# A change to a kernel

A Trainium2 kernel in raw Bass. Each change is traced through the code before it is run; then its result is given, and at the end why.

## The inputs

From the reference program:

~~~python
D_MODEL = 1024
BATCH = 1
SEQ = 1024
DEPTH = 1
GRID_W = 64
CTX_LEN = 256
D_MIX = 1024
D_FOURIER = 256
N_FOURIER_GROUPS = 4
FOURIER_GROUP = D_FOURIER // N_FOURIER_GROUPS
HEAD_DIM = 64
N_NA_HEADS = 12
D_NA = N_NA_HEADS * HEAD_DIM
NA_ROWS_MAX = 8
NA_COLS = 16
ROPE_THETA = 10000.0
N_GROUPS = 4
EXPERTS_PER_GROUP = 8
N_EXPERTS = N_GROUPS * EXPERTS_PER_GROUP
TOP_K = 2
D_EXPERT = 512
MOE_BLOCK = 128
N_MOD = 6
D_IN_PROJ = D_FOURIER + 3 * D_NA
EPS = 1e-6
kernel_name = "hymba_fnet_natten_hmoe_dit"
_drawn_inputs = setup_inputs
def setup_inputs(seed: int = 0) -> dict:
    key = jax.random.key(seed)
    ks = jax.random.split(key, 20)
    f32 = jnp.float32
    nrm = lambda k, shape, s: jax.random.normal(k, shape, f32) * s
    return {
        "x": nrm(ks[0], (BATCH, SEQ, D_MODEL), 1.0),
        "c": nrm(ks[1], (BATCH, D_MODEL), 1.0),
        "ctx": nrm(ks[2], (BATCH, CTX_LEN, D_MODEL), 1.0),
        "c_ctx": nrm(ks[3], (D_MODEL,), 1.0),
        "w_ada": nrm(ks[4], (DEPTH, D_MODEL, N_MOD * D_MODEL), 0.5 * D_MODEL ** -0.5),
        "b_ada": nrm(ks[5], (DEPTH, N_MOD * D_MODEL), 0.02),
        "g_norm1": 1.0 + nrm(ks[6], (DEPTH, D_MODEL), 0.05),
        "w_in": nrm(ks[7], (DEPTH, D_MODEL, D_IN_PROJ), D_MODEL ** -0.5),
        "w_fmix": nrm(ks[8], (DEPTH, D_FOURIER, D_FOURIER), D_FOURIER ** -0.5),
        "rpb": nrm(ks[9], (DEPTH, N_NA_HEADS, 2 * NA_ROWS_MAX - 1, 2 * NA_COLS - 1), 0.2),
        "g_out": 1.0 + nrm(ks[10], (DEPTH, D_MIX), 0.05),
        "w_out": nrm(ks[11], (DEPTH, D_MIX, D_MODEL), D_MIX ** -0.5),
        "g_norm2": 1.0 + nrm(ks[12], (DEPTH, D_MODEL), 0.05),
        "w_router_group": nrm(ks[13], (DEPTH, D_MODEL, N_GROUPS), D_MODEL ** -0.5),
        "w_router_expert": nrm(ks[14], (DEPTH, D_MODEL, N_EXPERTS), D_MODEL ** -0.5),
        "w_gate": nrm(ks[15], (DEPTH, N_EXPERTS, D_MODEL, D_EXPERT), D_MODEL ** -0.5),
        "w_up": nrm(ks[16], (DEPTH, N_EXPERTS, D_MODEL, D_EXPERT), D_MODEL ** -0.5),
        "w_down": nrm(ks[17], (DEPTH, N_EXPERTS, D_EXPERT, D_MODEL), D_EXPERT ** -0.5),
        "g_final": 1.0 + nrm(ks[18], (D_MODEL,), 0.05),
    }
def setup_inputs(seed=0):
    import zlib
    import numpy as np
    out = dict(_drawn_inputs(seed))
    spreads = {}
    factors = {'g_norm1': 3.441, 'rpb': 3.594, 'g_out': 3.268, 'g_norm2': 2.883}
    for name, (base, spread) in spreads.items():
        noise = np.random.default_rng([zlib.crc32(name.encode()), seed]).standard_normal(out[name].shape)
        drawn = base * np.exp(spread * noise) if base else spread * noise
        out[name] = __import__('jax').numpy.asarray(drawn.astype(out[name].dtype))
    for name, factor in factors.items():
        out[name] = (out[name] * factor).astype(out[name].dtype)
    return out
~~~

## The kernel

This version passes the check below. Parts that the changes do not touch are left out, as marked.

~~~python
from contextlib import ExitStack
import numpy as np
import concourse.bass as bass
from concourse import mybir
F32 = mybir.dt.float32
F32R = mybir.dt.float32r
BF16 = mybir.dt.bfloat16
I32 = mybir.dt.int32
ALU = mybir.AluOpType
ACT = mybir.ActivationFunctionType
AX = mybir.AxisListType
P = 128
D = 1024
KD = D // P
N = 1024
NT = N // P
L = 256
GW = 64
HD = 64
NH = 12
HP = NH // 2
DF = 256
DN = NH * HD
# ... lines 24 to 34 left out
LOC = max(max(n) for n in NEAR)
KEYS = LOC + L
# ... lines 37 to 39 left out
QUAD = 32
GROUPS = P // QUAD
BLOCKS = 3
CAP = BLOCKS * QUAD
SLICE = D // GROUPS
ES = DE // GROUPS
OVB = (2 * N) // (CAP + 1)
RC = 241
# ... lines 48 to 53 stand in the diff
WO_FIRST = 20
LISTED = 27
AWAKE_HEADS, AWAKE_SCORES = 16, 12
AWAKE_COLUMNS, AWAKE_TOKENS = 5, 20
AWAKE_SUMS, AWAKE_MIX, AWAKE_CHOICE, AWAKE_RANK, AWAKE_LIST, AWAKE_ROWS = 4, 3, 14, 12, 24, 30
DIRECT, SUMMED = (0, 2, 4, 7), (1, 3, 5, 6)
EARLY_CHOICE = 5
# ... lines 61 to 63 left out
    def __init__(self, engine, sem, base=0):
        self.engine, self.sem, self.base, self.n = engine, sem, base, 0
# ... lines 66 to 80 left out
        self.before, self.route_c = d["before"], d["route_c"]
class Mem:
    def __init__(self, nc, stack):
        self.nc, self.stack = nc, stack
    def sb(self, name, shape, dt=F32):
        return self.stack.enter_context(self.nc.sbuf_tensor(name, shape, dt))
    def ps(self, name, shape, dt=F32):
        return self.stack.enter_context(self.nc.psum_tensor(name, shape, dt))
    def sem(self, name):
        return self.stack.enter_context(self.nc.semaphore(name))
def halves_of(x):
    return x.rearrange("p (c n) -> p c n", c=2)
def first_tiles(nc, m, a, s):
    with ExitStack() as stack:
        t = Mem(nc, stack)
# ... lines 96 to 99 left out
        part = t.sb("part", [P, 2, KD])
# ... lines 101 to 243 left out
def load_pair(sp, a, s, hp):
    sp.dma_start(s.heads[hp % 2], a.qk_rows[hp]).then_inc(s.qk_in[hp % 2], 16)
def near_keys(i):
    half, j = tile_order()[i]
# ... lines 248 to 257 left out
def project(nc, m, a, s):
# ... lines 259 to 261 left out
    with ExitStack() as stack:
# ... lines 263 to 274 left out
        acc = [s.home[:, b * D:(b + 1) * D] for b in range(2)]
# ... lines 276 to 280 left out
        half, quarter = N // 2, N // 4
# ... lines 282 to 325 left out
        with nc.Block(no_gpsimd_drain=True) as block:
            @block.sync
            def _(sp):
# ... lines 329 to 337 left out
                def store_keys(p):
                    sp.wait_ge(moved, FIRST[QC0 + p + 1] - FIRST[1])
                    sp.dma_start(a.qk_rows[p][:, 3 * N:3 * N + L], kcon[p % 2]).then_inc(context_out[p % 2], 16)
# ... lines 341 to 378 left out
                sp.wait_ge(plain_out, 16 * HP)
                for w in range(2):
                    sp.wait_ge(turned_out[w], 16 * HP)
                    sp.wait_ge(context_out[w], 16 * (HP // 2))
# ... lines 383 to 388 left out
            def _(pool):
# ... lines 390 to 400 left out
                for i in range(2):
                    pool.memset(s.first_bias[i][:, LOC:LOC + L], 0.0).then_inc(folded[0], 1)
                pool.wait_ge(folded[0], FOLDS + 2)
            @block.scalar
            def _(act):
# ... lines 406 to 450 left out
                def key(p, g):
                    m = FIRST[QC0 + p] + 2 + g
                    act.wait_ge(done, m + 1)
                    if g == 2:
# ... lines 455 to 458 left out
                        act.activation(kcon[p % 2], p_a[m % 3][:, 0:L], ACT.Copy).then_inc(moved, 1)
# ... lines 460 to 538 left out
                act.wait_ge(roped[1], HP)
# ... lines 540 to 545 left out
            def _(dve):
# ... lines 547 to 559 left out
                def lows(g, halves=(0, 1)):
                    for r in halves:
                        part = (slice(None), slice(4 * r, 4 * r + 4), slice(g * 256, (g + 1) * 256))
                        dve.wait_ge(x_high, 2 * g + r + 1)
                        dve.tensor_tensor(s.x_low[part], s.mod[:, 4 * r:4 * r + 4, :], s.x_high[part], ALU.subtract).then_inc(x_low, 1)
# ... lines 565 to 672 left out
            def _(pe):
# ... lines 674 to 700 left out
                def part(c, k, x, n0, n1):
                    first = (k % 4) * 256
                    return half_chunk(s, x, 2 * c + k // 4)[:, first + n0:first + n1]
# ... lines 704 to 783 left out
                for p in range(HP):
# ... lines 785 to 791 left out
                    channels(c, 4, 1, slice(N, N + L))
# ... lines 793 to 804 left out
def attention(nc, m, a, s):
    TILES = tile_order()
    STEPS = HP * NT
    with ExitStack() as stack:
        t = Mem(nc, stack)
        head = lambda b, first, n: s.heads[b][:, first:first + n]
        qp, qr, kr = ([head(b, w * N, N) for b in range(2)] for w in range(3))
        kc = [head(b, 3 * N, L) for b in range(2)]
        square, last_square, scrap = s.raw[1][:, 0:512], s.raw[1][:, 512:512 + P], s.raw[1][:, 1023:1024]
# ... lines 814 to 820 stand in the diff
        spread = [s.spread[:, b * P:(b + 1) * P] for b in range(2)]
        p_s = t.ps("p_s", [P, 4 * 512])
        p_t = s.p_turn
        p_o = t.ps("p_o", [P, 512])
        v_in, tab_in, zeroed, c_in = s.v_in, [t.sem(f"tab_in{g}") for g in range(2)], t.sem("zeroed"), t.sem("c_in3")
# ... lines 826 to 828 left out
        def turned_keys(h, k, half, j):
# ... lines 830 to 832 left out
            return (k * P, P) if k < 2 else (L + sum(group[:k - 2]), group[k - 2])
# ... lines 834 to 840 left out
        with nc.Block(no_gpsimd_drain=True) as block:
            @block.sync
            def _(sp):
                def tables(hp, i):
                    load_bias(sp, a, table[:, i, :], hp, i, tab_in[i // 4])
                sp.dma_start(s.vctx[:], a.v_rows[N:N + L, :].rearrange("(c p) n -> p c n", p=P)).then_inc(c_in, 16)
# ... lines 847 to 849 left out
                for n in range(STEPS):
                    hp, i = divmod(n, NT)
                    if hp + 1 < HP:
                        sp.wait_ge(biased, 2 * max(n + 1, 3))
                        tables(hp + 1, i)
                    if i == 0 and 0 < hp and hp + 1 < HP:
                        load_pair(sp, a, s, hp + 1)
                    if i in (3, 5, 7) and hp + 1 < HP:
# ... lines 858 to 862 left out
                    if NT <= n < NT + EARLY:
                        k = MIX_ORDER[n - NT]
                        sp.dma_start(s.wo_raw[n - NT], a.w_out[k * P:(k + 1) * P, :]).then_inc(s.wo_in, 16)
                    if n == STEPS - NT + 2:
                        for k in range(EARLY, KD):
                            sp.dma_start(s.wo_raw[k], a.w_out[MIX_ORDER[k] * P:(MIX_ORDER[k] + 1) * P, :]).then_inc(s.wo_in, 16)
            @block.gpsimd
            def _(pool):
                pool.memset(table[:, :, LOC:LOC + L], 0.0).then_inc(zeroed, 1)
                pool.memset(s.acc, 0.0).then_inc(zeroed, 1)
                pool.wait_ge(zeroed, 2)
                def add_squares(hp, g):
# ... lines 875 to 878 left out
                    part = s.acc.rearrange("p (h n) -> p h n", h=2)[:, :, 2 * g * P:2 * (g + 1) * P]
                    pool.tensor_tensor(part, part, square.rearrange("p (h n) -> p h n", h=2), ALU.add).then_inc(summed, 1)
# ... lines 881 to 886 left out
                pool.wait_ge(squared, 2 * HP + 2)
                pool.wait_ge(summed, 2 * HP)
                part = late_tiles(s.acc)
                pool.tensor_tensor(part, part, square[:, 0:2 * P].rearrange("p (h n) -> p h n", h=2), ALU.add).then_inc(summed, 1)
                pool.wait_ge(summed, 2 * HP + 1)
            @block.scalar
            def _(act):
# ... lines 894 to 898 left out
                def square_pair(hp, g):
                    u = 2 * hp + g
                    part = nat_part(hp, g)
# ... lines 902 to 904 left out
                    act.activation(square.rearrange("p (h n) -> p h n", h=2), part, ACT.Square).then_inc(squared, 1)
                def split(i):
                    act.wait_ge(s.wo_in, 16 * EARLY)
                    k = MIX_ORDER[i]
                    act.activation(s.wo_high[i][:], s.wo_raw[i], ACT.Copy, scale=s.vcol[:, 80 + k:81 + k]).then_inc(s.half_high, 1)
                for n in range(STEPS + 2):
# ... lines 911 to 924 left out
                    if n == STEPS - NT + 3:
                        act.wait_ge(normed, STEPS - NT + 1)
                        for b in range(2):
                            act.activation(s.first_high[:, 3 * b:3 * b + 3, :], s.nat[:, 3 * b:3 * b + 3, 0:P], ACT.Copy).then_inc(first_split, 1)
                    if n == STEPS:
                        act.activation(scrap, s.ones[:, 0:1], ACT.Sqrt)
                        act.wait_ge(normed, STEPS - 2)
                        act.wait_ge(summed, 2 * HP)
                        act.activation(square[:, 0:2 * P].rearrange("p (h n) -> p h n", h=2), late_tiles(s.nat[:, HP - 1, :]), ACT.Square).then_inc(squared, 1)
# ... lines 934 to 940 left out
            def _(dve):
# ... lines 942 to 967 left out
                def invert(n):
                    dve.wait_ge(exped, 2 * n + 2)
                    c.step(dve.reciprocal(rinv[n % 2][:], rsum[n % 2][:]))
                    dve.tensor_copy(spread[n % 2].rearrange("p (h d) -> p h d", h=2),
                                    rinv[n % 2][:].unsqueeze(2).to_broadcast([P, 2, HD])).then_inc(inverted, 1)
# ... lines 973 to 983 left out
                def add_last(n):
                    hp, i, half, j = spots(n)
                    nat, acc = s.nat[:, hp, i * P:(i + 1) * P], s.acc[:, i * P:(i + 1) * P]
                    dve.wait_ge(normed, n + 1)
                    dve.wait_ge(summed, 2 * HP - 1)
                    c.step(dve.tensor_tensor(last_square, nat, nat, ALU.mult))
                    dve.tensor_tensor(acc, acc, last_square, ALU.add).then_inc(last_squares, 1)
                def first_low():
                    for b in range(2):
                        part = slice(3 * b, 3 * b + 3)
# ... lines 994 to 1014 left out
            def _(pe):
# ... lines 1016 to 1060 left out
                def weigh(n):
# ... lines 1062 to 1069 left out
                    if n == 0:
                        pe.wait_ge(c_in, 16)
                    for k in range(5):
                        for h in range(2):
# ... lines 1074 to 1078 left out
                            else:
                                far = k - 3 if h == 0 else k
                                v = s.vctx[:, far, hp * P + h * HD:hp * P + (h + 1) * HD]
# ... lines 1082 to 1084 left out
                def sums(*tiles):
                    for i in tiles:
                        pe.matmul(s.group_sums[:, i:i + 1], s.acc[:, i * P:(i + 1) * P], s.ones[:, 0:1], start=True, stop=True)
                for n in range(STEPS + 2):
# ... lines 1089 to 1096 left out
                    if n == STEPS:
                        pe.wait_ge(pt_dve, STEPS)
                        pe.wait_ge(summed, 2 * HP)
                        sums(0, 4, 1)
                sums(5)
                pe.wait_ge(summed, 2 * HP + 1)
# ... lines 1103 to 1110 left out
def mix_and_route(nc, m, a, s):
    with ExitStack() as stack:
        t = Mem(nc, stack)
        home = lambda first, n: s.arena[:, first * 512:(first + n) * 512]
        gate1, scale2, shift2 = s.raw[1][:, 0:D], s.raw[1][:, D:2 * D], home(18, 2)
# ... lines 1116 to 1123 stand in the diff
        consts = t.sb("route_c", [P, RC])
        desc, iota, digits = consts[:, 0:NT * EPG].rearrange("p (i e) -> p i e", i=NT), consts[:, 64:64 + P], consts[:, 192:224]
        junk = t.sb("junk4", [P, D], BF16)
# ... lines 1127 to 1134 left out
        p_r = t.ps("p_r", [P, 512])
        c_in, x_in = s.const_in, s.x_in
        split_high, split_low = t.sem("split_high"), t.sem("split_low")
# ... lines 1138 to 1143 stand in the diff
        chosen, placed, exps_in, exps = t.sem("chosen"), t.sem("placed"), t.sem("exps_in"), t.sem("exps")
        coded, matched, listed_ok = t.sem("coded"), t.sem("matched"), t.sem("listed_ok")
        small = lambda name, *shape: t.sb(name, [P, *shape])
# ... lines 1147 to 1159 left out
        def rows(w, n, i0, i1):
            if n % 2 == 1:
                return nt_odd[w][:, i0:i1, :]
            if i0 >= HP:
                return f_first[w][:, i0 - HP:i1 - HP, :]
            return (s.first_high, s.first_low)[w][:, i0:i1, :]
# ... lines 1166 to 1169 left out
        with nc.Block(no_gpsimd_drain=True) as block:
            @block.sync
            def _(sp):
                def latents(i):
                    if i >= EARLY:
                        sp.wait_ge(s.half_low, WO_FIRST + i + 1)
                    sp.dma_start(s.x1[:, i, :], a.x_perm[i * P:(i + 1) * P, :]).then_inc(x_in[i % 2], 16)
                def row(j, dst):
                    sp.dma_start(dst, a.vec_rows[j:j + 1, :].to_broadcast([P, D])).then_inc(s.first_in, 16)
# ... lines 1179 to 1183 left out
                sp.dma_start(consts[:], a.route_c).then_inc(c_in, 16)
                sp.dma_start(before[:], a.before.bitcast(BF16)).then_inc(c_in, 16)
                sp.dma_start(wr[:], a.w_router.rearrange("(k p) n -> p k n", p=P)).then_inc(c_in, 16)
                for i in range(1, NT):
                    if i >= 2:
                        sp.wait_ge(x_in[i % 2], 16 * (i // 2 + 1))
                    latents(i)
# ... lines 1191 to 1202 stand in the diff
                load_chunk(sp, a, s.raw[2], s.loaded[1], 0, 1)
            @block.gpsimd
            def _(pool):
# ... lines 1206 to 1212 left out
                pool.wait_ge(c_in, 48)
                c.step(pool.tensor_tensor(wrs[:, :, 0:NG + NE], wr[:], s.scale2[:].unsqueeze(2).to_broadcast([P, KD, NG + NE]), ALU.mult))
                pool.wait_ge(chosen, 4)
                for d in range(2):
                    pool.tensor_tensor(code[:, :, d, :], one_e.rearrange("p (k e) -> p k e", e=NE),
                                       digits[:, 2 * NT * d:2 * NT * (d + 1)].unsqueeze(2).to_broadcast([P, 2 * NT, NE]), ALU.mult).then_inc(coded, 1)
# ... lines 1219 to 1225 left out
            def _(act):
                def nat_part(n, b):
                    return s.nat[:, 3 * b:3 * b + 3, n * P:(n + 1) * P]
                def high(n):
                    if n >= 2:
                        act.wait_ge(mixed, n - 1)
                    for b in range(2):
                        act.activation(rows(0, n, 3 * b, 3 * b + 3), nat_part(n, b), ACT.Copy).then_inc(split_high, 1)
                def high_f(n):
                    act.wait_ge(scaled, n + 2)
                    if n >= 2:
                        act.wait_ge(mixed, n - 1)
                    act.activation(rows(0, n, HP, KD), s.fout[:, :, n * P:(n + 1) * P], ACT.Copy).then_inc(split_high, 1)
                def split(i):
                    k = MIX_ORDER[i]
                    act.wait_ge(s.wo_in, 16 * KD)
                    act.activation(s.wo_high[i][:], s.wo_raw[i], ACT.Copy, scale=s.vcol[:, 80 + k:81 + k]).then_inc(s.half_high, 1)
# ... lines 1243 to 1292 left out
            def _(dve):
# ... lines 1294 to 1296 left out
                def group_sums():
                    ts(ss[:, 1, :], s.group_sums[:, 0:NT], 1.0 / DN, None, ALU.mult).then_inc(sums_ok, 1)
# ... lines 1299 to 1305 left out
                def scale_f(n):
                    dve.wait_ge(turned, run_f(n))
                    f = s.fout[:, :, n * P:(n + 1) * P]
                    tt(f, f, p_r[:, 0:P].unsqueeze(1).to_broadcast([P, 2, P]), ALU.mult).then_inc(scaled, 1)
                def low(n):
                    for b in range(2):
                        dve.wait_ge(split_high, 3 * n + b - 1)
                        tt(rows(1, n, 3 * b, 3 * b + 3), s.nat[:, 3 * b:3 * b + 3, n * P:(n + 1) * P],
                           rows(0, n, 3 * b, 3 * b + 3), ALU.subtract).then_inc(split_low, 1)
                def low_f(n):
                    dve.wait_ge(split_high, 3 * n + 1)
                    tt(rows(1, n, HP, KD), s.fout[:, :, n * P:(n + 1) * P], rows(0, n, HP, KD), ALU.subtract).then_inc(split_low, 1)
                def split(i):
                    k = MIX_ORDER[i]
                    dve.wait_ge(s.half_high, WO_FIRST + i + 1)
                    stt(s.wo_low[i][:], s.wo_raw[i], s.vcol[:, 80 + k:81 + k], s.wo_high[i][:], ALU.mult, ALU.subtract).then_inc(s.half_low, 1)
                def residual(n):
                    dve.wait_ge(mixed, n + 1)
# ... lines 1324 to 1333 left out
                def residual_last():
                    n = NT - 1
                    dve.wait_ge(x_in[n % 2], 16 * (n // 2 + 2))
                    for h in range(2):
                        w = slice(h * 512, (h + 1) * 512)
                        x1 = s.x1[:, n, w]
                        dve.wait_ge(mixed, NT + h)
# ... lines 1341 to 1397 left out
                def choose_experts(t):
# ... lines 1399 to 1404 left out
                    tt(both[:, t, :].rearrange("p i (g e) -> p i g e", g=NG), goh[:, t].unsqueeze(3).to_broadcast([P, n, NG, EPG]),
                       esum[:, t].unsqueeze(2).to_broadcast([P, n, NG, EPG]), ALU.mult).then_inc(chosen, 1)
# ... lines 1407 to 1420 left out
                early, late = slice(0, EARLY_CHOICE), slice(EARLY_CHOICE, NT)
                for n in range(NT):
# ... lines 1423 to 1446 left out
                    if n == EARLY_CHOICE:
                        dve.wait_ge(c_in, 48)
                        choose_group(early)
                dve.wait_ge(logits, NT + 1)
                take_logits(late)
                choose_group(late)
                in_group(late)
                choose_experts(late)
                halves = one_e.rearrange("p (k n) -> p k n", k=2)
                dve.wait_ge(scaled_last, 2)
                for k in range(2):
                    step(tt(halves[:, k].rearrange("p (i g e) -> p i g e", i=NT, g=NG), goh[:].unsqueeze(3).to_broadcast([P, NT, NG, EPG]),
                            eoh[:, k].unsqueeze(2).to_broadcast([P, NT, NG, EPG]), ALU.mult))
                dve.sem_inc(chosen, 1)
                dve.wait_ge(placed, 1)
                step(tt(pick.rearrange("p (k i) e -> p k (i e)", k=2), halves, p_r[:, 0:NT * NE].unsqueeze(1).to_broadcast([P, 2, NT * NE]), ALU.mult))
                step(dve.tensor_reduce(rk, pick, AX.X, ALU.add))
                dve.wait_ge(h_out[0], 16 * NT // 2)
                for u in range(0, 2 * NT, 4):
                    tt(match[:, u:u + 4, :], iota.unsqueeze(1).to_broadcast([P, 4, P]), rk[:, u:u + 4].unsqueeze(2).to_broadcast([P, 4, P]),
# ... lines 1467 to 1473 left out
                step(ts(wrap[:], digits1, float(GROUPS), float(GROUPS * N), ALU.mult, ALU.add))
                stt(listed[:, 0, :], digits0, -float(GROUPS * P), wrap[:], ALU.mult, ALU.add).then_inc(listed_ok, 1)
                step(stt(rowf[:], digits0, -float(GROUPS * P), wrap[:], ALU.mult, ALU.add))
                step(stt(wrap[:], digits2, float(GROUPS * N), rowf[:], ALU.mult, ALU.add))
                ts(listed[:, 1, :], wrap[:], float(GROUPS * N), None, ALU.add).then_inc(listed_ok, 1)
# ... lines 1479 to 1494 left out
            def _(pe):
                def turn_f(n):
                    pe.wait_ge(scaled, n + 1)
                    pe.transpose(p_r[:, 0:P], ratio[:, n:n + 1].to_broadcast([P, P]), s.ident[:]).then_inc(turned, 1)
                def part(n, h, i):
                    w = slice(h * 512, (h + 1) * 512)
                    return products(pe, p_y[n % 2][:, h, :], rows(0, n, i, i + 1)[:, 0, :], rows(1, n, i, i + 1)[:, 0, :],
                                    s.wo_high[i][:, w], s.wo_low[i][:, w], start=(i == 0), stop=(i == KD - 1))
# ... lines 1503 to 1518 stand in the diff
                        for i in range(HP, KD):
                            if n == 0 and h == 0:
                                pe.wait_ge(s.half_low, WO_FIRST + i + 1)
                            last = part(n, h, i)
                        if n == NT - 1 and h == 0:
                            last.then_inc(mixed, 1)
                    last.then_inc(mixed, 1)
# ... lines 1526 to 1546 left out
                def route_shift():
                    pe.wait_ge(pool_ok, 6)
                    for k in range(KD):
                        last = pe.matmul(p_l[:, NT * 36:(NT + 1) * 36], s.shift2[:, k:k + 1].to_broadcast([P, P]), wr[:, k, :],
# ... lines 1551 to 1595 left out
                for w in range(2):
                    pe.wait_ge(listed_ok, w + 1)
                    for b in range(BLOCKS):
                        for g in range(GROUPS):
                            last = pe.matmul(p_spread[w][g * QUAD:(g + 1) * QUAD, b * NE:(b + 1) * NE], s.ident[:, b * QUAD:(b + 1) * QUAD], listed[:, w, :],
# ... lines 1601 to 1606 left out
def gather(pool, a, s, n, b):
    slices = a.h_rows.rearrange("n (g d) -> (n g) d", g=GROUPS)
    pool.indirect_dma_start(s.xg[n % 2][:, b * SLICE:(b + 1) * SLICE], None, slices, bass.IndirectOffsetOnAxis(ap=s.token[:, b, n:n + 1], axis=0),
                            bounds_check=GROUPS * N - 1, oob_is_err=False).then_inc(s.gathered[n % 2], 16)
# ... lines 1611 to 1615 left out
    c.step(dve.scalar_tensor_tensor(token, rowf, 2.0 * N, wrap, ALU.add, ALU.add))
    c.step(dve.tensor_scalar(row, rowf, 2.0 * N, None, ALU.add))
class ExpertTiles:
    def __init__(self, t, s):
# ... lines 1620 to 1626 stand in the diff
        self.x_whole = s.keep.rearrange("p (k q) -> p k q", k=KD)
        self.h_whole = s.silu5.rearrange("p (k q) -> p k q", k=KE)
        self.consts = t.sb("route_c5", [P, RC])
# ... lines 1630 to 1638 left out
        self.gate2, self.gate2_slices = t.sb("gate2_rows", [P, D]), t.sb("gate2_slices", [P, SLICE])
class OverTables:
# ... lines 1641 to 1675 left out
    def owners(self, pool, c, s):
        tt, ts, now, other = pool.tensor_tensor, pool.tensor_scalar, self.upto, self.spent
        ends = self.wide[0:1, 0:OVB * NE].rearrange("p (b e) -> p b e", b=OVB)
        c.step(tt(ends, now[0:1, :].unsqueeze(1).to_broadcast([1, OVB, NE]), self.iota[0:1, 0:OVB].unsqueeze(2).to_broadcast([1, OVB, NE]), ALU.subtract))
# ... lines 1680 to 1684 left out
    def starts(self, pool, c):
        U, tt = 2 * NT, pool.tensor_tensor
        pick = self.wide[:, 0:U * NE].rearrange("p (u e) -> p u e", u=U)
        c.step(tt(pick, self.one_e.rearrange("p (u e) -> p u e", u=U), self.first.unsqueeze(1).to_broadcast([P, U, NE]), ALU.mult))
# ... lines 1689 to 1694 left out
    def blocks(self, pool, c):
# ... lines 1696 to 1701 left out
        c.step(tt(hit, self.start.unsqueeze(2).to_broadcast([P, U, OVB]), self.iota[:, 0:OVB].unsqueeze(1).to_broadcast([P, U, OVB]), ALU.subtract))
        c.step(ts(hit, hit, 0.0, None, ALU.is_equal))
        for d in range(2):
            c.step(tt(self.code[:, :, d, :], hit, self.digits[d].unsqueeze(2).to_broadcast([P, U, OVB]), ALU.mult))
# ... lines 1706 to 1710 left out
class ExpertSems:
    def __init__(self, t, s):
        self.loaded, self.gathered, self.used = s.loaded, s.gathered, t.sem("used")
# ... lines 1714 to 1718 left out
def load_chunk(sp, a, raw, loaded, e, j):
    if j < 4:
        src = (a.w_gate, a.w_up)[j // 2][e].rearrange("(p k) n -> p k n", p=P)[:, 4 * (j % 2):4 * (j % 2) + 4, :]
    else:
        src = a.w_down[e].rearrange("(p k) n -> p k n", p=P)[:, 2 * (j - 4):2 * (j - 4) + 2, :]
    sp.dma_start(raw[:, :].rearrange("p (k n) -> p k n", k=src.shape[1]), src).then_inc(loaded, 16)
def every(x, k, count):
    return x.rearrange("p (q k) -> p k q", k=count)[:, k, :]
def part_order():
    order = []
    for n in range(NE + 1):
        order += [(n, c) for c in range(2) if n < NE] + [(n - 1, 2)] * (n >= 1)
    return order, {part: i for i, part in enumerate(order)}
def part_chunks(c):
    return (4, 5) if c == 2 else (c, c + 2)
# ... lines 1734 to 1737 left out
def experts(nc, a, s):
    with ExitStack() as stack:
        t = Mem(nc, stack)
# ... lines 1741 to 1743 left out
def main_experts(nc, a, s, x, q, spare, last):
    loaded, used, gathered, scattered = q.loaded, q.used, q.gathered, q.scattered
    x_turned, silu_ok, h_ok, h_turned, y_made, y_ok = q.x_turned, q.silu_ok, q.h_ok, q.h_turned, q.y_made, q.y_ok
# ... lines 1747 to 1753 stand in the diff
    silu, h = (v[:, 0:BLOCKS * ES].rearrange("p (b e) -> p b e", b=BLOCKS) for v in (x.silu, x.h))
    quad = lambda g: slice(g * QUAD, (g + 1) * QUAD)
    def used_by(n, c):
        return place[n, c] + 1
    with nc.Block() as block:
# ... lines 1759 to 1774 stand in the diff
            sp.wait_ge(used, used_by(NE - 2, 2))
            for b in range(2):
                sp.wait_ge(scattered[b], 16 * BLOCKS * ((NE - 1 - b) // 2 + (NE - 1 - b) % 2))
            last.first_rows(sp, last.a_in)
            sp.wait_ge(used, len(order))
# ... lines 1780 to 1782 left out
        def _(pool):
            y_slices = a.y_rows.rearrange("n (g d) -> (n g) d", g=GROUPS)
            def scatter(n):
                for b in range(BLOCKS):
                    pool.wait_ge(y_ok, BLOCKS * n + b + 1)
                    pool.indirect_dma_start(y_slices, bass.IndirectOffsetOnAxis(ap=s.row[:, b, n:n + 1], axis=0),
                                            x.y[n % 2][:, b * SLICE:(b + 1) * SLICE], None,
                                            bounds_check=2 * GROUPS * N - 1, oob_is_err=False).then_inc(scattered[n % 2], 16)
# ... lines 1791 to 1793 left out
            for n in range(NE):
# ... lines 1795 to 1797 left out
                if n == 1:
                    pool.wait_ge(c_in, SLICES_IN)
# ... lines 1800 to 1816 left out
                if n + 2 < NE:
                    for b in range(1, BLOCKS):
                        pool.wait_ge(used, used_by(n, b - 1))
# ... lines 1820 to 1830 left out
        def _(act):
            for n in range(NE):
                act.wait_ge(used, used_by(n, 1))
# ... lines 1834 to 1840 left out
        def _(dve):
            c = s.chain.on(dve)
            def turn_x(n):
                dve.wait_ge(gathered[n % 2], 16 * BLOCKS * (n // 2 + 1))
                if n >= 2:
                    dve.wait_ge(used, used_by(n - 2, 1))
                dve.transpose(x.xt[n % 2][:].rearrange("p k b q -> p k (b q)").rearrange("p k (b q) -> p k b q", b=BLOCKS),
                              x.xg[n % 2][:, 0:BLOCKS * SLICE].rearrange("p (b q k) -> p k b q", b=BLOCKS, k=KD)).then_inc(x_turned, 1)
            def hidden(n):
# ... lines 1850 to 1854 left out
                if n >= 2:
                    dve.wait_ge(used, used_by(n - 2, 2))
                dve.transpose(x.ht[n % 2][:], h.rearrange("p b (q k) -> p k b q", k=KE)).then_inc(h_turned, 1)
            def move_y(n):
                if n == 0:
                    dve.wait_ge(c_in, SLICES_IN)
                for b in range(BLOCKS):
                    if b == BLOCKS - 1:
                        dve.wait_ge(used, used_by(n, 2))
# ... lines 1864 to 1867 left out
                    dve.tensor_tensor(x.y[n % 2][:, b * SLICE:(b + 1) * SLICE], sums[:, b, :], x.gate2_slices[:], ALU.mult).then_inc(y_ok, 1)
# ... lines 1869 to 1880 left out
            dve.wait_ge(c_in, ROWS_IN)
# ... lines 1882 to 1884 left out
        def _(pe):
            stay_awake(pe, x.p_hl[:, 0, :], s.ident[:], AWAKE_ROWS)
            def first_layer(n):
# ... lines 1888 to 1890 left out
                for c in range(2):
                    i = place[n, c]
                    pe.wait_ge(loaded[i % SLOTS], 32 * (i // SLOTS + 1))
# ... lines 1894 to 1900 left out
                    last.then_inc(used, 1)
            def second_layer(n):
# ... lines 1903 to 1906 left out
                pe.wait_ge(loaded[i % SLOTS], 32 * (i // SLOTS + 1))
                weights = x.slots[i % SLOTS].rearrange("p (k n) -> p k n", k=KE)
                for b in range(BLOCKS):
# ... lines 1910 to 1913 left out
                    last.then_inc(used if b == BLOCKS - 1 else y_made, 1)
# ... lines 1915 to 1928 left out
def spare_blocks(t, a, s, x, q):
# ... lines 1930 to 1972 left out
    def scalar(act, count):
        def body(n):
            act.wait_ge(q.x_turned, n + NE + 1)
            act.activation(x.x_whole, x.p_x[:], ACT.Copy).then_inc(q.x_copied, 1)
            act.wait_ge(q.used, n * 3 + PARTS + 1)
# ... lines 1978 to 1981 left out
    def vector(dve, count):
        def body(n):
            dve.wait_ge(q.silu_ok, n + NE + 1)
            dve.wait_ge(q.used, n * 3 + PARTS + 2)
            dve.tensor_tensor(x.h, x.silu, x.p_u[:], ALU.mult).then_inc(q.h_ok, 1)
            dve.wait_ge(q.used, n * 3 + PARTS + 3)
# ... lines 1988 to 1990 left out
    def tensor(pe, count):
        def body(n):
# ... lines 1993 to 1997 left out
            for j in range(4):
                pe.wait_ge(q.loaded[j // 2], (n + USES + 1) * 32)
# ... lines 2000 to 2003 left out
                if j % 2 == 1:
                    last.then_inc(q.used, 1)
# ... lines 2006 to 2010 left out
            for j in (4, 5):
                pe.wait_ge(q.loaded[j // 2], (n + USES + 1) * 32)
# ... lines 2013 to 2017 left out
            last.then_inc(q.used, 1)
# ... lines 2019 to 2021 left out
def finish(t, a, s, x, q):
    last = Buffers()
# ... lines 2024 to 2027 left out
    eps, half = t.sb("eps6", [P, 2]), t.sb("half6", [P, NT])
# ... lines 2029 to 2038 left out
        last = SUM_ORDER[NT - 1]
# ... lines 2040 to 2101 left out
    def vector(dve):
# ... lines 2103 to 2111 left out
        def norm(i):
            part = slice(i, i + 1)
# ... lines 2114 to 2148 left out
        for h, w in enumerate((left, right)):
            stt(s.x1[:, 6, w], banks[6][:, h, :], rstd[:, 6:7], gains[:, w], ALU.mult, ALU.mult).then_inc(scaled, 1)
    last.a_in, last.first_rows, last.diagonals = a_in, first_rows, diagonals
    last.sync, last.gpsimd, last.tensor, last.scalar, last.vector = sync, gpsimd, tensor, scalar, vector
    return last
def build(nc, arrays, out):
# ... lines 2155 to 2159 left out
    a.v_rows = nc.dram_tensor("v_rows", (N + L, DN), F32).ap()
    a.vec_rows = nc.dram_tensor("vec_rows", (4, D), F32).ap()
    a.qk_rows = nc.dram_tensor("qk_rows", (HP, P, 3 * N + L), F32).ap()
    with ExitStack() as stack:
        m = Mem(nc, stack)
# ... lines 2165 to 2177 left out
        s.loaded, s.gathered = [m.sem(f"loaded{j}") for j in range(SLOTS)], [m.sem(f"gathered{b}") for b in range(2)]
        s.raw_all = m.sb("raw", [P, RING * CHUNK])[:]
        s.raw = [s.raw_all[:, r * CHUNK:(r + 1) * CHUNK] for r in range(RING)]
        flat = s.x1[:].rearrange("p a b -> p (a b)")
        s.heads = [flat[:, (1 - b) * 4 * D:(1 - b) * 4 * D + 3 * N + L] for b in range(2)]
# ... lines 2183 to 2189 left out
        with ExitStack() as begin:
            b = Mem(nc, begin)
            s.cond = b.sb("cond", [P, 2 * KD])
            s.mod, s.home = b.sb("mod", [P, KD, 2 * P]), b.sb("home", [P, CHUNK])
            s.x_high, s.x_low = (b.sb(n, [P, KD, N + L], F32R) for n in ("tokens_high", "tokens_low"))
            s.w_high2, s.w_low2 = (b.sb(n, [P, WHALVES, CHUNK // 2], F32R) for n in ("half_high", "half_low"))
# ... lines 2196 to 2200 left out
            project(nc, b, a, s)
        s.arena = m.sb("arena", [P, KD * (N + L)])
        with ExitStack() as shared:
# ... lines 2204 to 2210 stand in the diff
        s.token, s.row = (keep_part(s, n).bitcast(I32).rearrange("p (b e) -> p b e", b=BLOCKS) for n in ("token", "row"))
        with ExitStack() as mixer:
# ... lines 2213 to 2229 stand in the diff
    g = x.reshape(2, QR, 4, QC, *x.shape[1:]).swapaxes(1, 2)
    return np.ascontiguousarray(g[:, :, ::-1, ::-1].reshape(x.shape))
def grid_order(x):
# ... lines 2233 to 2235 left out
def weight_chunks(w_in):
    qk = w_in[:, DF:DF + 2 * DN].reshape(-1, 2 * NH, HD)[:, :, HEAD_ORDER].reshape(-1, 2, HP, P)
    values = [w_in[:, DF + 2 * DN + 256 * t:DF + 2 * DN + 256 * (t + 1)] for t in range(DN // 256)]
    pairs = [qk[:, :, p].reshape(-1, 2 * P) for p in range(HP)]
    chunks = np.stack(values + pairs + [w_in[:, 0:DF]])
    return np.ascontiguousarray(chunks.reshape(-1, KD, P, 256).transpose(0, 2, 1, 3))
def tile_order():
    return [(half, j) for j in range(4) for half in range(2)]
def bias_tiles(rpb):
    out = np.zeros((NH, NT, P, LOC), np.float32)
    for i, (h, j) in enumerate(tile_order()):
# ... lines 2247 to 2256 left out
def shape_constants():
# ... lines 2258 to 2268 left out
    half = HD // 4
# ... lines 2270 to 2284 left out
    r[:, 240] = np.arange(P) // QUAD
# ... lines 2286 to 2315 left out
~~~

## The check

Each version is built for the chip and then run in the instruction-level simulator with its race detector on. The run must end, and the outputs must be finite and agree with the reference within bounds. A version can fail by a data race, a semaphore race, a deadlock, NaN or inf, wrong values, a read of memory that it has not written, or a refusal by the build. The simulator fills memory that was never written with NaN and refuses most reads of bytes that still belong to an earlier tile.

## Change 1, to the kernel above

~~~diff
--- before.py
+++ after.py
@@ -48,6 +48,7 @@
 CHUNKS, CHUNK = 6, 2048
 RING = 4
 SLOTS = 8
+FIRST_SLOT = 5
 WHALVES = 3
 MIX_ORDER = [2, 3, 4, 5, 6, 7, 0, 1]
 EARLY = 4
@@ -814,7 +815,7 @@
         vh, table = s.vh, s.low_home[:, 0:NT * N].rearrange("p (i n) -> p i n", i=NT)
         SPLIT_AT = {2 * NT + 6 * i: i for i in range(EARLY)}
         STORE_AT = {2 * NT + 2: 0, 3 * NT + 2: 1, 4 * NT + 2: 2, 4 * NT + 6: 3}
-        prob = [t.sb(f"prob{b}", [P, 2, KEYS]) for b in range(2)]
+        prob = [s.prob0, t.sb("prob1", [P, 2, KEYS])]
         TURNS = 10 * P
         probt = [t.sb(f"probt{b}", [P, TURNS + P]) for b in range(2)]
         top, rsum, rinv = ([s.raw[1][:, first + 16 * b:first + 16 * b + 2] for b in range(2)] for first in (768, 800, 832))
@@ -1116,8 +1117,7 @@
         xt = [s.raw[2][:, b * D:(b + 1) * D].rearrange("p (k n) -> p k n", k=KD) for b in range(2)]
         xrow, gated = [home(12 + 2 * b, 2) for b in range(2)], home(16, 2)
         one_e, rk, total = (keep_part(s, n) for n in ("one_e", "rk", "total"))
-        f_first = [t.sb(n, [P, KD - HP, P], F32R) for n in ("f_high", "f_low")]
-        nt_odd = [t.sb(n, [P, KD, P], F32R) for n in ("nt_high", "nt_low")]
+        f_first, nt_odd = s.f_first, [s.nt_high, t.sb("nt_low", [P, KD, P], F32R)]
         wr = t.sb("wr", [P, KD, NG + NE])
         wrs, pair = t.sb("wrs", [P, KD, P // 2]), t.sb("pair", [P, NG + NE])
         before, ones_b = t.sb("before", [P, P], BF16), t.sb("ones_b", [P, P], BF16)
@@ -1138,6 +1138,7 @@
         pool_ok, sums_ok, rooted, scaled = t.sem("pool_ok4"), t.sem("sums_ok4"), t.sem("rooted4"), t.sem("scaled4")
         turned, t_act, t_dve = t.sem("turned4"), t.sem("t_act4"), t.sem("t_dve4")
         mixed, added, scaled2 = t.sem("mixed"), t.sem("added"), t.sem("scaled5")
+        wo_freed = t.sem("wo_freed")
         scaled_last = t.sem("scaled_last")
         routed, moved_l = t.sem("routed"), t.sem("moved_l")
         logits, h_out = t.sem("logits"), [t.sem(f"h_out{b}") for b in range(2)]
@@ -1191,12 +1192,17 @@
                 load_chunk(sp, a, s.raw[0], s.loaded[0], 0, 0)
                 sp.wait_ge(split_low, 3 * NT - 2)
                 load_chunk(sp, a, s.raw[3], s.loaded[1], 0, 3)
-                sp.wait_ge(mixed, NT + 1)
                 load_chunk(sp, a, s.late_raw[0], s.loaded[2], 1, 0)
                 load_chunk(sp, a, s.late_raw[1], s.loaded[2], 1, 2)
-                for w, (e, chunks) in enumerate(((1, (1, 3)), (0, (4, 5)))):
-                    for c, j in enumerate(chunks):
-                        load_chunk(sp, a, s.ahead[:, w, c * CHUNK:(c + 1) * CHUNK], s.loaded[3 + w], e, j)
+                for c in range(2):
+                    sp.wait_ge(wo_freed, c + 1)
+                    for w, (e, chunks) in enumerate(((1, (1, 3)), (0, (4, 5)))):
+                        load_chunk(sp, a, s.ahead[:, w, c * CHUNK:(c + 1) * CHUNK], s.loaded[3 + w], e, chunks[c])
+                sp.wait_ge(mixed, NT + 1)
+                for i in range(FIRST_SLOT, SLOTS):
+                    n, c = part_order()[0][i]
+                    for w, j in enumerate(part_chunks(c)):
+                        load_chunk(sp, a, s.last_slots[i - FIRST_SLOT][:, w * CHUNK:(w + 1) * CHUNK], s.loaded[i], n, j)
                 sp.wait_ge(scaled_last, 1)
                 load_chunk(sp, a, s.raw[1], s.loaded[0], 0, 2)
                 sp.wait_ge(logits, NT + 1)
@@ -1503,16 +1509,18 @@
                 def mix_na(n):
                     if n >= 2:
                         pe.wait_ge(added, 2 * (n - 2) + 1)
-                    for i0, i1 in ((0, 3), (3, HP)):
+                    for i0, i1 in ((0, 3), (3, HP)) if n < NT - 1 else ((0, 2), (2, 4), (4, HP)):
                         if n == 0 and i0 == 3:
                             turn_f(0)
                         if n >= 1:
-                            pe.wait_ge(split_low, 3 * n + i0 // 3 - 1)
+                            pe.wait_ge(split_low, 3 * n + (i1 - 1) // 3 - 1)
                         for h in range(2):
                             for i in range(i0, i1):
                                 if n == 0 and h == 0:
                                     pe.wait_ge(s.half_low, WO_FIRST + i + 1)
-                                part(n, h, i)
+                                last = part(n, h, i)
+                        if n == NT - 1 and i1 <= EARLY:
+                            last.then_inc(wo_freed, 1)
                 def mix_f(n):
                     pe.wait_ge(split_low, 3 * n + 1)
                     for h in range(2):
@@ -1620,7 +1628,7 @@
         self.raw = s.raw + s.late_raw
         self.slots = [s.raw_all[:, 0:2 * CHUNK], s.raw_all[:, 2 * CHUNK:4 * CHUNK], s.late_all]
         self.slots += [s.ahead[:, w, :] for w in range(2)]
-        self.slots += [t.sb(f"slot{i}", [P, 2 * CHUNK])[:] for i in range(len(self.slots), SLOTS)]
+        self.slots += s.last_slots
         self.xg, self.y, self.silu, self.h = s.xg, s.y5, s.silu5, s.h5
         self.xt = [t.sb(f"xt{b}", [P, KD, BLOCKS, QUAD]) for b in range(2)]
         self.ht = [t.sb(f"ht{b}", [P, KE, BLOCKS, QUAD]) for b in range(2)]
@@ -1747,7 +1755,6 @@
     c_in, over_ready, over_listed = s.const_in, q.over_ready, q.over_listed
     over = OverTables(s, x)
     order, place = part_order()
-    PRELOADED = 5
     SLICES_IN, ROWS_IN = 128, 160
     gate_up = x.p_layers[:, 0:BLOCKS, 0:2 * ES].rearrange("p b (w e) -> p b w e", w=2)
     sums = x.p_layers[:, BLOCKS:2 * BLOCKS, 0:SLICE]
@@ -1759,16 +1766,14 @@
         @block.sync
         def _(sp):
             sp.dma_start(x.consts[:], a.route_c).then_inc(c_in, 16)
+            for g in range(GROUPS):
+                sp.dma_start(x.gate2_slices[quad(g), :], a.vec_rows[3:4, g * SLICE:(g + 1) * SLICE].to_broadcast([QUAD, SLICE])).then_inc(c_in, 16)
             for i, (n, c) in enumerate(order):
-                if i < PRELOADED:
+                if i < SLOTS:
                     continue
-                if i >= SLOTS:
-                    sp.wait_ge(used, i - SLOTS + 1)
+                sp.wait_ge(used, i - SLOTS + 1)
                 for w, j in enumerate(part_chunks(c)):
                     load_chunk(sp, a, x.slots[i % SLOTS][:, w * CHUNK:(w + 1) * CHUNK], loaded[i % SLOTS], n, j)
-                if i == PRELOADED:
-                    for g in range(GROUPS):
-                        sp.dma_start(x.gate2_slices[quad(g), :], a.vec_rows[3:4, g * SLICE:(g + 1) * SLICE].to_broadcast([QUAD, SLICE])).then_inc(c_in, 16)
             sp.dma_start(x.gate2[:], a.vec_rows[3:4, :].to_broadcast([P, D])).then_inc(c_in, 16)
             sp.wait_ge(over_listed, 1)
             sp.dma_start(x.over_work[:], a.g_final.to_broadcast([P, D])).then_inc(c_in, 16)
@@ -2204,7 +2209,17 @@
             early = Mem(nc, shared)
             w_high, w_low = ([early.sb(f"{n}{j}", [P, CHUNK], F32R) for j in range(EARLY // 2)] for n in ("w_high", "w_low"))
             s.wo_high, s.wo_low = ([w[i // 2][:, (i % 2) * D:(i % 2 + 1) * D] for i in range(EARLY)] for w in (w_high, w_low))
+            s.acc = early.sb("acc", [P, N])[:]
+            s.first_high, s.first_low = (early.sb(n, [P, HP, P], F32R) for n in ("first_high", "first_low"))
+            with ExitStack() as heads:
+                hh = Mem(nc, heads)
+                s.low_home, s.prob0 = hh.sb("low_home", [P, NT * N + L]), hh.sb("prob0", [P, 2, KEYS])
+            for half, n in ((s.wo_high, "wo_high"), (s.wo_low, "wo_low")):
+                half += [early.sb(f"{n}{i}", [P, D], F32R) for i in range(EARLY, KD)]
+            s.f_first = [early.sb(n, [P, KD - HP, P], F32R) for n in ("f_high", "f_low")]
+            s.nt_high = early.sb("nt_high", [P, KD, P], F32R)
         s.ahead = m.sb("ahead", [P, 2, 2 * CHUNK])
+        s.last_slots = [m.sb(f"slot{i}", [P, 2 * CHUNK])[:] for i in range(FIRST_SLOT, SLOTS)]
         part = lambda first, n: s.arena[:, first * 512:(first + n) * 512]
         s.xg, s.late_raw, s.late_all = [part(0, 2), part(2, 2)], [part(4, 4), part(8, 4)], part(4, 8)
         s.y5, s.silu5, s.h5, s.keep = [part(12, 2), part(14, 2)], part(16, 1), part(17, 1), part(18, 2)
@@ -2213,17 +2228,13 @@
             mm = Mem(nc, mixer)
             s.nat = s.arena[:, 0:HP * N].rearrange("p (k n) -> p k n", k=HP)
             s.wo_raw = [s.arena[:, (HP + i) * D:(HP + i + 1) * D] for i in range(EARLY)] + [s.x1[:, i, :] for i in range(EARLY, KD)]
-            s.acc = mm.sb("acc", [P, N])[:]
-            s.first_high, s.first_low = (mm.sb(n, [P, HP, P], F32R) for n in ("first_high", "first_low"))
             s.p_turn = mm.ps("p_turn", [P, 3 * 512])
             s.group_sums = s.p_turn[:, 3 * 512 - 2 * NT:3 * 512]
             with ExitStack() as heads:
                 hh = Mem(nc, heads)
-                s.vctx, s.low_home = hh.sb("vctx", [P, 2, DN]), hh.sb("low_home", [P, NT * N + L])
+                s.vctx = hh.sb("vctx", [P, 2, DN])
                 s.spread = s.low_home[:, NT * N:NT * N + L]
                 attention(nc, hh, a, s)
-            for half, n in ((s.wo_high, "wo_high"), (s.wo_low, "wo_low")):
-                half += [mm.sb(f"{n}{i}", [P, D], F32R) for i in range(EARLY, KD)]
             mix_and_route(nc, mm, a, s)
         experts(nc, a, s)
 def query_order(x):
~~~

### Trace

1. The diff, in order.
   - `FIRST_SLOT = 5`.
   - `prob[0]` becomes `s.prob0`; `prob1` stays in attention.
   - `f_first` and `nt_high` come from `s`; `nt_low` stays local.
   - New semaphore `wo_freed`.
   - SP in the mix phase: `late_raw` loads lose the `mixed` wait, `ahead` loads wait on `wo_freed`, and slots 5 to 7 load after `mixed >= NT + 1`.
   - `mix_na`: three ranges for the last tile, a new `split_low` formula, and increments of `wo_freed`.
   - `ExpertTiles.slots` takes `s.last_slots`.
   - Experts' SP: `gate2_slices` loads come first and parts below `SLOTS` are skipped.
   - `build`: `acc`, `first_*`, `low_home`, `prob0`, `wo_*4..7`, `f_*` and `nt_high` move under `shared`; `last_slots` is allocated after it.

2. Layout, in KiB from the start of `shared`.
   - `w_high` is 0-16, `w_low` 16-32, `acc` 32-36, `first_high` 36-39, `first_low` 39-42.
   - The inner scope puts `low_home` (8448 words = 33 KiB) at 42-75 and `prob0` from 75.
   - After it closes, `wo_high4..7` is 42-58, `wo_low4..7` 58-74, `f_high` and `f_low` 74-76, `nt_high` 76-80.
   - After `shared` closes, `ahead` takes 0-32 and three slots of 16 KiB take 32-80. Mixer tiles start at 80.

3. Does `prob0` run past 80 into `vctx` or `prob1`? It has room for 5120 bytes, that is `KEYS <= 640`. `weigh` runs `for k in range(5)` and `TURNS = 10 * P` holds two heads of five chunks of at most 128 keys, so `KEYS` is at most 640. The geometry agrees: 12 rows by at most 32 columns is 384 near keys, plus 256. The fit is at most exact, and `prob0` ends by 80.

4. Is there growth in space? In attention, the old form held 32+10+6+33+10+11 = 102 KiB; the new form holds 80+6+5+11 = 102. In the mix phase the old `nt_high` ended at 32+10+32+2+4 = 80 and `nt_low` followed; the new addresses are the same. Experts held 32+48 and still do. No growth in whole KiB.

5. Scope aliases inside one phase: `low_home` and `prob0` are used only in the attention block. `wo_*4..7`, `f_first` and `nt_high` reuse those bytes and are written in the mix block, after attention's block has ended. `first_high` is written in attention at 36-39, which no attention tile shares. `acc` is cleared by Pool under its own bytes. Each is written before it is read.

6. `ahead` over the early weights. `ahead[:, 0, 0:2048]` is `wo_high` 0 and 1, `ahead[:, 1, 0:2048]` is `wo_low` 0 and 1; c = 1 covers 2 and 3. For n = 7 the ranges are (0,2), (2,4), (4,6). After (0,2) both h have run i = 0, 1, so `wo_freed` is 1; after (2,4) it is 2; (4,6) fails `i1 <= EARLY`. SP waits 1 before c = 0 and 2 before c = 1. The Trainium skill, on TensorE, states that matmuls start and complete in program order, so the last one's increment covers earlier tiles too. `mix_f` uses only i = 6, 7. DVE's read of `wo_high` while making `wo_low` precedes PE's `half_low` wait at n = 0. The overwrite is ordered.

7. Could the split ranges read a row piece early? For n < 7: (0,3) gives `2 // 3 = 0`, wait 3n - 1; (3,6) gives `5 // 3 = 1`, wait 3n. Those equal the old values. For n = 7: (0,2) waits 20, (2,4) waits 21, (4,6) waits 21. The lows for n = 7 bring `split_low` to 20 and 21, and `low_f(7)` to 22. Index 2 needs the first, index 3 the second. Correct.

8. Does the finer split disturb accumulation? `start=(i == 0)` fires once per bank `p_y[1][:, h, :]`, h = 0 and 1 being different 2 KiB banks. Parts 1 to 7 follow without start. Sums are the same in the same order per bank.

9. `late_raw` without `mixed`. It covers arena columns 2048-6144, which is `nat` for k = 2 to 5. Readers printed in this phase are ACT `high` and DVE `low`. SP has just waited `split_low >= 3 * NT - 2` = 22, the final value, posted by DVE after `low(7)`; each `low` waited for ACT's `split_high` on the same piece. PE reads `rows`, not `nat`. `wo_raw` starts at column 6144, and `xrow` at 12*512 = 6144. The weaker wait still covers it.

10. Slots 5 to 7 over 32-80. `mixed` counts 7 for n = 0..6, then 8 and 9 in `mix_f(7)`; SP waits 9. By then PE has finished with `first_*`, `wo_*4..7`, `f_*` and `nt_high`, and the ACT and DVE accesses to them precede PE's waits. `acc` was last read, in printed lines, by attention's `sums`. Lines between 1526 and 1595 and 1127-1159 are left out; whether some later tile or keep-awake matmul names these bytes is not printed.

11. Slot contents: the order is (0,0),(0,1),(1,0),(1,1),(0,2),(2,0),(2,1),(1,2). `ahead` w = 0 gets expert 1 chunks 1, 3 = item 3; w = 1 gets expert 0 chunks 4, 5 = item 4. Items 5, 6, 7 take chunks (0,2), (1,3), (4,5) of experts 2, 2, 1. Each `loaded[5..7]` gets 32, and PE waits `32 * (i // SLOTS + 1)` = 32. At i = 8 SP waits `used >= 1` and refills slot 0 as before; item 13 waits `used >= 6` before slot 5. Counts agree.

12. Deadlock? SP's new waits need PE to reach `mix_na(7)` and `mix_f(7)`. PE there needs `added` and `split_low`; the row loads for the residual are issued earlier in SP's loop. `wo_freed` comes before `mixed`, matching SP's order. No cycle shows.

13. `c_in`: 48 from the mix phase, 64 with `x.consts`, 128 after four slices, which matches `SLICES_IN`. Can `gate2` stand in for a missing slice? SP reaches it only after late `used` waits, which need DVE past `move_y(0)` and hence past 128. `gate2` and `over_work` bring 144 and 160. Closed. `PRELOADED` has no printed reader left.

14. Forecast: every count and byte range closes. The riskiest new access is the early `ahead` load over live early weights, closed by `last.then_inc(wo_freed, 1)` after both halves; next is the slot load over the 32-80 region, closed by `mixed >= NT + 1`. The remaining doubt is an unprinted use of those bytes. A pass is expected.

Verdict before the run: it passes the check (chance of passing: 85 in 100).

### Result

The version passed the check. It also gave the right result on a Trainium2 chip.

## Why change 1 passed

A near version read memory that it had not written, or went out of bounds:

~~~text
RuntimeError: Attempt to read data for sbuf tensor slot5 (id: 107) accessed memory that's potentially conflicting with
  - early_slot5 (line 87, 
~~~

From that version to this one (the hunks that bear on the fault; 3 others are left out):

~~~diff
--- before.py
+++ after.py
@@ -1630,5 +1629,5 @@
         self.slots = [s.raw_all[:, 0:2 * CHUNK], s.raw_all[:, 2 * CHUNK:4 * CHUNK], s.late_all]
         self.slots += [s.ahead[:, w, :] for w in range(2)]
-        self.slots += [t.sb(f"slot{i}", [P, 2 * CHUNK])[:] for i in range(FIRST_SLOT, SLOTS)]
+        self.slots += s.last_slots
         self.xg, self.y, self.silu, self.h = s.xg, s.y5, s.silu5, s.h5
         self.xt = [t.sb(f"xt{b}", [P, KD, BLOCKS, QUAD]) for b in range(2)]
@@ -2211,8 +2210,15 @@
             w_high, w_low = ([early.sb(f"{n}{j}", [P, CHUNK], F32R) for j in range(EARLY // 2)] for n in ("w_high", "w_low"))
             s.wo_high, s.wo_low = ([w[i // 2][:, (i % 2) * D:(i % 2 + 1) * D] for i in range(EARLY)] for w in (w_high, w_low))
+            s.acc = early.sb("acc", [P, N])[:]
+            s.first_high, s.first_low = (early.sb(n, [P, HP, P], F32R) for n in ("first_high", "first_low"))
+            with ExitStack() as heads:
+                hh = Mem(nc, heads)
+                s.low_home, s.prob0 = hh.sb("low_home", [P, NT * N + L]), hh.sb("prob0", [P, 2, KEYS])
+            for half, n in ((s.wo_high, "wo_high"), (s.wo_low, "wo_low")):
+                half += [early.sb(f"{n}{i}", [P, D], F32R) for i in range(EARLY, KD)]
+            s.f_first = [early.sb(n, [P, KD - HP, P], F32R) for n in ("f_high", "f_low")]
+            s.nt_high = early.sb("nt_high", [P, KD, P], F32R)
         s.ahead = m.sb("ahead", [P, 2, 2 * CHUNK])
-        with ExitStack() as later:
-            late = Mem(nc, later)
-            s.last_slots = [late.sb(f"early_slot{i}", [P, 2 * CHUNK])[:] for i in range(FIRST_SLOT, SLOTS)]
+        s.last_slots = [m.sb(f"slot{i}", [P, 2 * CHUNK])[:] for i in range(FIRST_SLOT, SLOTS)]
         part = lambda first, n: s.arena[:, first * 512:(first + n) * 512]
         s.xg, s.late_raw, s.late_all = [part(0, 2), part(2, 2)], [part(4, 4), part(8, 4)], part(4, 8)
~~~

The easiest place to break is the identity of slots 5 to 7. SP now fills them in the mix phase, and PE reads them in the experts phase. `s.last_slots = [m.sb(f"slot{i}", ...)` allocates them once in the outer scope, and `self.slots += s.last_slots` hands the same tensors to the experts, so writer and reader share one name.

The near version filled `early_slot{i}` tiles from a scope already closed, then read new `t.sb(f"slot{i}", ...)` tiles. Its message names a read of `slot5` conflicting with `early_slot5`. The rule comes from the message and the stated check: most reads, under a new tile, of bytes still belonging to an earlier one are refused.

A lifetime must hold too. The early tiles occupy 0-80 KiB, then `ahead` takes 0-32 and the slots 32-80. The old contents are finished under their own names before the loads. `last.then_inc(wo_freed, 1)` guards the two `ahead` rounds, and `sp.wait_ge(mixed, NT + 1)`, value 9, guards the slots. That PE increments cover earlier matmuls comes from the Trainium skill on TensorE: matmuls complete in program order.

The trace in hindsight. The forecast was right. Steps 2, 6 and 10 decided the lifetimes: the layout, `wo_freed` 1 and 2, and `mixed` 9 all recount. Step 11 matched slot contents and counts (32 per `loaded[5..7]`) but never asked under which tensor name PE reads them, the point on which the near version failed; only step 1 mentions `s.last_slots`. Step 3's 384 near keys, step 12's absence of a cycle and step 13's claim about `move_y(0)` lean on left-out lines; step 10 said so for its own gap. The pass settles step 10's doubt about an unprinted use of 32-80 KiB only as far as the simulator run and the one correct chip result reach.

To carry over. When a prefetch moves into an earlier phase, check that the DMA fills the very tensor the later phase reads, not a second allocation on the same bytes. Then check that the last reader of the previous contents is ordered before each load.
